# A change to a kernel

A Trainium2 kernel in Tile for eight cores. Each change is traced through the code before it is run; then its result is given, and at the end why.

## The inputs

From the reference program:

~~~python
D_MODEL = 1024
BATCH = 1
SEQ = 1024
DEPTH = 1
CHUNK = 64
Q_BLOCK = 128
A_HEADS = 8
A_HEAD_DIM = 64
A_WIDTH = A_HEADS * A_HEAD_DIM
IDX_HEADS = 8
IDX_DIM = 64
TOPK_MAX = 256
REL_BUCKETS = 32
REL_MAX_DIST = 128
B_WIDTH = 512
CONV_K = 31
PLE_DIM = 256
EPS = 1e-6
IN_SIZES = (A_WIDTH, A_WIDTH, A_WIDTH, A_WIDTH,
            IDX_HEADS * IDX_DIM, IDX_DIM, IDX_HEADS,
            2 * B_WIDTH, B_WIDTH,
            D_MODEL, D_MODEL)
IN_WIDTH = 4 * A_WIDTH + IDX_HEADS * IDX_DIM + IDX_DIM + IDX_HEADS + 3 * B_WIDTH + 2 * D_MODEL
kernel_name = "hybrid_dsa_conformer_gated_block"
_first_inputs = setup_float32
_narrow_inputs = setup_float32
~~~

The reference program's inputs, by name, type and shape, before any split over the cores:

~~~text
x: bfloat16 [1, 1024, 1024]
p: bfloat16 [1, 1, 1024, 256]
norm_in_g: bfloat16 [1, 1024]
w_in: bfloat16 [1, 1024, 6216]
conv_w: bfloat16 [1, 31, 1, 512]
conv_b: bfloat16 [1, 512]
conv_ln_g: bfloat16 [1, 512]
conv_ln_b: bfloat16 [1, 512]
w_branch_a: bfloat16 [1, 512, 1024]
w_branch_b: bfloat16 [1, 512, 1024]
w_out: bfloat16 [1, 1024, 1024]
ple_norm_g: bfloat16 [1, 1024]
w_ple_gate: bfloat16 [1, 1024, 1024]
w_ple_proj: bfloat16 [1, 256, 1024]
rel_bias: bfloat16 [32, 8]
final_norm_g: bfloat16 [1024]
~~~

## The kernel

This version passes the check below.

~~~python
import numpy as np
import ml_dtypes
import concourse.bass as bass
from concourse import mybir
from concourse.replica_groups import get_cc_xor_peer_info
ALL = ("core_a", "core_b", "hbm")
BF = mybir.dt.bfloat16
FH = mybir.dt.float16
F32 = mybir.dt.float32
ACTF = mybir.ActivationFunctionType
ALU = mybir.AluOpType
AX = mybir.AxisListType
GROUPS = [list(range(8))]
BIG = 1.0e30
NT = 16
TOPK = 256.0
def input_shard_spec():
    return {"x": (None, ALL, None), "p": (None, None, ALL, None)}
def _bucket_onehot():
    import math
    rel = np.arange(384) - 255
    half, max_exact = 16, 8
    base = np.where(rel > 0, half, 0)
    n = np.abs(rel)
    nf = np.maximum(n, 1).astype(np.float32)
    large = max_exact + (
        np.log(nf / np.float32(max_exact)).astype(np.float32)
        / np.float32(math.log(128 / max_exact))
        * np.float32(half - max_exact)
    ).astype(np.int32)
    large = np.minimum(large, half - 1)
    b = base + np.where(n < max_exact, n, large)
    oh = np.zeros((32, 384), np.float32)
    oh[b, np.arange(384)] = 1.0
    oh[15] -= 1.0
    return oh.astype(ml_dtypes.bfloat16)
def kernel(tc, ins, outs):
    nc = tc.nc
    x, p, w_in = ins["x"], ins["p"], ins["w_in"]
    out = outs[0]
    V, S, G, T, Q = nc.vector, nc.scalar, nc.gpsimd, nc.tensor, nc.sync
    bf = lambda a: np.ascontiguousarray(a.astype(ml_dtypes.bfloat16))
    c_onehot = nc.inline_tensor(_bucket_onehot(), name="c_onehot")
    c_mask = nc.inline_tensor(
        bf(np.where(np.arange(1792) < 896, -BIG, 0.0)[None, :]), name="c_mask")
    pw2 = (1.0 + 2.0**-12) * (2.0 ** -np.arange(1, NT + 2))
    c_pow2 = nc.inline_tensor(np.tile(pw2.astype(np.float32), (128, 1)), name="c_pow2")
    with (
        tc.sbuf_pool(name="c", bufs=1) as C,
        tc.psum_pool(name="ps", bufs=4) as PS,
        tc.psum_pool(name="pb", bufs=2) as PB,
        tc.psum_pool(name="pa", bufs=1) as PA,
        tc.tile_pool(name="dr", bufs=1, space=bass.MemoryType.DRAM) as DR,
    ):
        def ps(shape, dt=F32):
            return PS.tile(shape, dt, name="psf", tag="psf")
        def pb_(shape, dt=F32):
            return PB.tile(shape, dt, name="psb", tag="psb")
        xo = C.tile([128, 1024], BF, name="xo")
        Q.dma_start(out=xo[:], in_=x[0, :, :])
        pid = nc.sync.partition_id()
        pidv = nc.vector.partition_id()
        pida = nc.scalar.partition_id()
        g8 = C.tile([8, 128], BF, name="g8")
        Q.dma_start(out=g8[:], in_=ins["norm_in_g"][0, :].rearrange("(k p) -> k p", p=128))
        w_kw = C.tile([128, 8, 72], BF, name="w_kw")
        kp = lambda ap: ap.rearrange("(k p) c -> p k c", p=128)
        Q.dma_start(out=w_kw[:], in_=kp(w_in[0, :, 2560:2632]))
        kT = C.tile([64, 8, 1024], FH, name="kT")
        w_qi = C.tile([128, 8, 512], BF, name="w_qi", tag="w_qi")
        Q.dma_start(out=w_qi[:], in_=kp(w_in[0, :, 2048:2560]))
        def shard(dst, c0, n):
            Q.dma_start(out=dst, in_=kp(w_in[0, :, bass.ds(pid * n + c0, n)]))
        w_kv = C.tile([128, 8, 128], BF, name="w_kv")
        shard(w_kv[:, :, 0:64], 512, 64)
        shard(w_kv[:, :, 64:128], 1024, 64)
        cw = C.tile([33, 128], BF, name="cw")
        G.memset(cw[:], 0.0)
        for b in range(2):
            Q.dma_start(out=cw[1 - b : 32 - b, b * 64 : b * 64 + 64], in_=ins["conv_w"][0, :, 0, bass.ds(pid * 64, 64)])
            Q.dma_start(out=cw[32:33, b * 64 : b * 64 + 64], in_=ins["conv_b"][0:1, bass.ds(pid * 64, 64)])
        maskb = C.tile([128, 1024], BF, name="maskb")
        Q.dma_start(out=maskb[:, 0:896], in_=c_mask[0:1, bass.ds(pid * 128, 896)].to_broadcast([128, 896]))
        pow2 = C.tile([128, NT + 1], F32, name="pow2")
        Q.dma_start(out=pow2[:], in_=c_pow2[:, :])
        onehot = C.tile([32, 384], BF, name="onehot")
        Q.dma_start(out=onehot[:], in_=c_onehot[:, :])
        rb = C.tile([32, 8], BF, name="rb")
        Q.dma_start(out=rb[:], in_=ins["rel_bias"][:, :])
        dum = C.tile([128, 512], FH, name="dum")
        G.memset(dum[:], 0.0)
        mhalf = C.tile([128, 1], F32, name="mhalf")
        V.memset(mhalf[:], -0.5)
        ones = C.tile([128, 128], BF, name="ones")
        V.memset(ones[:], 1.0)
        ident = C.tile([128, 128], BF, name="ident")
        G.affine_select(ident[:], ones[:], pattern=[[-1, 128]], compare_op=ALU.is_equal, fill=0.0,
                        base=0, channel_multiplier=1)
        identh = C.tile([128, 128], FH, name="identh")
        V.tensor_copy(identh[:], ident[:])
        flip = C.tile([128, 128], BF, name="flip")
        G.affine_select(flip[:], ones[:], pattern=[[1, 128]], compare_op=ALU.is_equal, fill=0.0,
                        base=-127, channel_multiplier=1)
        V.memset(maskb[:, 896:1024], 0.0)
        V.memset(maskb[0:64, 960:1024], -BIG)
        acc = PA.tile([128, 1024], F32, name="acc", tag="acc")
        for _ in range(8):
            T.matmul(acc[:, 0:512], dum[:, 0:128], dum[:], start=True, stop=True)
        kix2 = C.tile([64, 16, 128], FH, name="kix2")
        hTall = C.tile([128, 8, 8, 128], FH, name="hTall")
        vv = C.tile([128, 8, 8, 66], FH, name="vv")
        crecv = C.tile([128, 8, 64], FH, name="crecv")
        grb = C.tile([128, 8, 256], FH, name="grb")
        gra = C.tile([128, 8, 128], FH, name="gra")
        cc_cm = tc.collective(
            replica_groups=GROUPS,
            shared_outs=[kix2[:], hTall[:], kT[:], vv[:], crecv[:], grb[:], gra[:]], sems=7)
        cc = cc_cm.__enter__()
        junk = C.tile([128, 1024], BF, name="junk")
        junka = C.tile([128, 1024], BF, name="junka")
        ss2 = C.tile([128, 2], F32, name="ss2")
        S.activation(junka[:, 0:512], xo[:, 0:512], ACTF.Square, accum_out=ss2[:, 0:1])
        V.tensor_tensor_reduce(junk[:, 512:1024], xo[:, 512:1024], xo[:, 512:1024], 1.0, 0.0,
                               ALU.mult, ALU.add, ss2[:, 1:2])
        ms = C.tile([128, 1], F32, name="ms")
        V.tensor_tensor(ms[:], ss2[:, 0:1], ss2[:, 1:2], ALU.add)
        V.tensor_scalar(ms[:], ms[:], 1.0 / 1024, 1e-6, ALU.mult, ALU.add)
        r_o = C.tile([128, 1], F32, name="r_o")
        G.tensor_tensor(r_o[:], ms[:], mhalf[:], ALU.pow)
        gT = C.tile([128, 8], F32, name="gT")
        pg = ps([128, 8], BF)
        T.transpose(pg[:], g8[:], ident[0:8, 0:8])
        S.copy(gT[:], pg[:])
        hn = C.tile([128, 1024], FH, name="hn")
        hT = C.tile([128, 8, 128], FH, name="hT")
        for half in range(2):
            sl = slice(half * 512, half * 512 + 512)
            V.tensor_scalar(hn[:, sl], xo[:, sl], r_o[:], None, ALU.mult)
            pt = ps([128, 4, 128], FH)
            for k in range(4):
                kk = half * 4 + k
                T.transpose(pt[:, k, :], hn[:, kk * 128 : kk * 128 + 128], identh[:])
            if half == 0:
                V.tensor_tensor(hT[:, 0:4, :], pt[:], gT[:, 0:4].unsqueeze(2).to_broadcast([128, 4, 128]), ALU.mult)
            else:
                for k in range(4):
                    S.mul(hT[:, 4 + k, :], pt[:, k, :], gT[:, 4 + k : 5 + k])
        for _ in range(2):
            T.matmul(acc[:, 0:512], hT[:, 0, :], dum[:], start=True, stop=True)
        pk = ps([64, 128])
        for k in range(8):
            T.matmul(pk[:], w_kw[:, k, 0:64], hT[:, k, :], start=(k == 0), stop=(k == 7))
        kix_my = C.tile([64, 128], FH, name="kix_my")
        V.tensor_copy(kix_my[:], pk[:])
        for d in range(2):
            with tc.high_priority():
                cc.remote_dma_broadcast_einops(kix2[:, d * 8 : d * 8 + 8, :], kix_my[:], remote_sem=cc.sems[0],
                                               repeat="R p f -> S p R f")
        cc.wait_inc(cc.sems[0], 32, acquire=[kix2[:]])
        with tc.high_priority():
            cc.remote_dma_broadcast_einops(hTall[:], hT[:], remote_sem=cc.sems[1], repeat="R p k f -> S p R k f")
        cc.wait_inc(cc.sems[1], 16, acquire=[hTall[:]])
        pw = ps([128, 8])
        for k in range(8):
            T.matmul(pw[:], hT[:, k, :], w_kw[:, k, 64:72], start=(k == 0), stop=(k == 7))
        wabs = C.tile([128, 8], F32, name="wabs")
        S.activation(wabs[:], pw[:], ACTF.Abs)
        wsg = C.tile([128, 8], F32, name="wsg")
        V.tensor_scalar(wsg[:], pw[:], 0.0, 2.0, ALU.is_ge, ALU.mult)
        V.tensor_scalar(wsg[:], wsg[:], -1.0, None, ALU.add)
        wmx = C.tile([128, 1], F32, name="wmx")
        V.tensor_reduce(wmx[:], wabs[:], AX.X, ALU.max)
        V.tensor_scalar(wmx[:], wmx[:], 1e-30, 64.0, ALU.max, ALU.mult)
        V.reciprocal(wmx[:], wmx[:])
        V.tensor_scalar(wabs[:], wabs[:], wmx[:], None, ALU.mult)
        dsg = C.tile([128, 8, 128], FH, name="dsg")
        for h in range(8):
            V.tensor_scalar(dsg[:, h, :], identh[:], wsg[:, h : h + 1], None, ALU.mult)
        qix = C.tile([128, 4, 128], FH, name="qix")
        for _ in range(2):
            T.matmul(acc[:, 0:512], hT[:, 7, :], dum[:], start=True, stop=True)
        pq = ps([128, 4, 128])
        for m in range(4):
            for k in range(8):
                T.matmul(pq[:, m, :], w_qi[:, k, m * 128 : m * 128 + 128], hT[:, k, :],
                         start=(k == 0), stop=(k == 7))
        S.copy(qix[:, 0:2], pq[:, 0:2])
        V.tensor_copy(qix[:, 2:4], pq[:, 2:4])
        for _ in range(6):
            T.matmul(acc[:, 0:512], qix[:, 0, :], dum[:], start=True, stop=True)
        cwT = C.tile([128, 34], F32, name="cwT")
        pcw = ps([128, 34], BF)
        T.transpose(pcw[:, 0:33], cw[:], ident[0:33, 0:33])
        S.copy(cwT[:, 0:33], pcw[:, 0:33])
        kixr = C.tile([128, 8, 128], FH, name="kixr")
        for n in range(2):
            V.tensor_copy(kixr[0:64, n * 4 : n * 4 + 4], kix2[:, bass.ds(pidv + 1 + 4 * n, 4), :])
            S.copy(kixr[64:128, n * 4 : n * 4 + 4], kix2[:, bass.ds(pida + 1 + 4 * n, 4), :])
        tab = C.tile([8, 384], BF, name="tab")
        pbt = ps([8, 384])
        T.matmul(pbt[:], rb[:], onehot[:], start=True, stop=True)
        S.copy(tab[:], pbt[:])
        tabd = DR.tile([8, 384], BF, name="tabd")
        Q.dma_start(out=tabd[:], in_=tab[:])
        Hk = C.tile([128, 8, 256], BF, name="Hk")
        win = tabd[:, 0:256]
        Q.dma_start(out=Hk[:], in_=bass.AP(win.tensor, win.offset, [[1, 128], [384, 8], [1, 256]]))
        def gate(dst, after):
            G.tensor_copy(dst, after)
        def wload(src, kt, c0, n, name, after, tag=None):
            t = C.tile([128, kt, n], BF, name=name, tag=tag or name)
            if after is not None:
                gate(t[0:1, 0, 0:1], after)
            Q.dma_start(out=t[:], in_=kp(src[0, :, c0 : c0 + n]))
            return t
        g1 = kix2[0:1, 15, 0:1]
        w_gl = C.tile([128, 8, 128], BF, name="w_gl")
        gate(w_gl[0:1, 0, 0:1], g1)
        shard(w_gl[:, :, 0:64], 2632, 64)
        shard(w_gl[:, :, 64:128], 2632 + 512, 64)
        w_q = wload(w_in, 8, 0, 512, "w_q", g1)
        w_gb = C.tile([128, 8, 256], BF, name="w_gb")
        gate(w_gb[0:1, 0, 0:1], g1)
        shard(w_gb[:, :, 0:128], 5192, 128)
        shard(w_gb[:, :, 128:192], 1536, 64)
        shard(w_gb[:, :, 192:256], 3656, 64)
        cwh = C.tile([128, 32], BF, name="cwh")
        gate(cwh[0:1, 0:1], g1)
        G.tensor_scalar(cwh[:], cwT[:, 0:32], 0.5, None, ALU.mult)
        dg = C.tile([128, 32, 64], BF, name="dg")
        for b in range(2):
            G.affine_select(dg[b * 64 : b * 64 + 64], cwh[b * 64 : b * 64 + 64].unsqueeze(2).to_broadcast([64, 32, 64]),
                            pattern=[[0, 32], [-1, 64]], compare_op=ALU.is_equal, fill=0.0, base=0,
                            channel_multiplier=1)
        rl = C.tile([128, 8, 1024], FH, name="rl", tag="big16")
        s = C.tile([128, 1024], F32, name="s")
        hi = C.tile([128, 2], F32, name="hi")
        nlo = C.tile([128, 2], F32, name="nlo")
        pend = []
        def score_sum(n, h):
            sl = slice(n * 512, n * 512 + 512)
            T.matmul(acc[:, sl], dsg[:, h, :], rl[:, h, sl], start=(h == 0), stop=(h == 7))
        for n in range(2):
            sl = slice(n * 512, n * 512 + 512)
            for hp in range(4):
                pds = [(pb_ if (n * 4 + hp) % 3 == 2 else ps)([128, 512]) for _ in range(2)]
                for b in range(2):
                    T.matmul(pds[b][:], qix[b * 64 : b * 64 + 64, hp, :], kixr[b * 64 : b * 64 + 64, n * 4 : n * 4 + 4, :],
                             start=True, stop=True)
                S.activation(rl[:, 2 * hp, sl], pds[0][:], ACTF.Relu, scale=wabs[:, 2 * hp : 2 * hp + 1])
                V.tensor_scalar(rl[:, 2 * hp + 1, sl], pds[1][:], 0.0, wabs[:, 2 * hp + 1 : 2 * hp + 2], ALU.max, ALU.mult)
                pend.append((n, 2 * hp))
                pend.append((n, 2 * hp + 1))
                while len(pend) > 4:
                    score_sum(*pend.pop(0))
            if n == 0:
                continue
            while pend:
                score_sum(*pend.pop(0))
        for n in range(2):
            sl = slice(n * 512, n * 512 + 512)
            V.tensor_tensor_reduce(s[:, sl], acc[:, sl], maskb[:, sl], 1.0, -3e38, ALU.add, ALU.max, hi[:, n : n + 1])
            V.tensor_tensor_reduce(junk[:, sl], maskb[:, sl], acc[:, sl], 1.0, -3e38, ALU.subtract, ALU.max,
                                   nlo[:, n : n + 1])
        with tc.high_priority():
            hi1 = C.tile([128, 1], F32, name="hi1")
            nlo1 = C.tile([128, 1], F32, name="nlo1")
            V.tensor_tensor(hi1[:], hi[:, 0:1], hi[:, 1:2], ALU.max)
            V.tensor_tensor(nlo1[:], nlo[:, 0:1], nlo[:, 1:2], ALU.max)
            rng = C.tile([128, 1], F32, name="rng")
            V.tensor_tensor(rng[:], hi1[:], nlo1[:], ALU.add)
            wid = C.tile([128, NT + 1], F32, name="wid")
            V.tensor_scalar(wid[:], pow2[:], rng[:], None, ALU.mult)
            slk = C.tile([128, 1], F32, name="slk")
            V.scalar_tensor_tensor(slk[:], rng[:], 2.0**-13, nlo1[:], ALU.mult, ALU.add)
            nslk = C.tile([128, 1], F32, name="nslk")
            V.tensor_scalar(nslk[:], slk[:], -1.0, None, ALU.mult)
            one = lambda name: C.tile([128, 1], F32, name=name, bufs=3)
            e = wid[:, 0:1]
            ub = nslk
            for i in range(NT):
                last = i == NT - 1
                c1, e2, ub2 = one("c1"), one("e"), one("ub")
                V.scalar_tensor_tensor(junk[:], s[:], e, ub[:].to_broadcast([128, 1024]), ALU.subtract, ALU.is_ge,
                                       accum_out=c1[:])
                V.scalar_tensor_tensor(ub2[:], e, ub[:], wid[:, i : i + 1] if last else wid[:, i + 1 : i + 2],
                                       ALU.add, ALU.subtract)
                V.tensor_scalar(e2[:], c1[:], TOPK - 0.5, wid[:, i : i + 1], ALU.is_ge, ALU.mult)
                e, ub = e2[:], ub2
            t1 = one("t1")
            V.tensor_tensor(t1[:], e, ub[:], ALU.add)
            M = C.tile([128, 1024], BF, name="M")
            V.tensor_scalar(M[:], s[:], t1[:], BIG, ALU.is_lt, ALU.mult)
        u2 = C.tile([128, 528], BF, name="u2")
        G.memset(u2[:, 0:15], 0.0)
        for n in range(2):
            pu = pb_([128, 512])
            for k in range(8):
                T.matmul(pu[:], w_gl[:, k, :], hTall[:, n * 4 : n * 4 + 4, k, :], start=(k == 0), stop=(k == 7))
            th = C.tile([64, 256, 2], FH, name="th", bufs=2)
            S.activation(th[:], pu[64:128].rearrange("p (a b) -> p a b", b=2), ACTF.Tanh, scale=0.5)
            lin = C.tile([64, 256, 2], FH, name="lin", bufs=2)
            S.copy(lin[:], pu[0:64].rearrange("p (a b) -> p a b", b=2))
            G.tensor_tensor(th[:], th[:], lin[:], ALU.mult)
            for b in range(2):
                G.tensor_tensor(u2[b * 64 : b * 64 + 64, 15 + n * 256 : 271 + n * 256], th[:, :, b], lin[:, :, b], ALU.add)
        kmy = C.tile([64, 16, 128], FH, name="kmy")
        vT = C.tile([64, 8, 128], FH, name="vT")
        vmy = C.tile([128, 16, 66], FH, name="vmy")
        G.memset(vmy[:, :, 64:66], 2.0)
        for n in range(2):
            pp = ps([128, 4, 128])
            for k in range(8):
                T.matmul(pp[:], w_kv[:, k, :], hTall[:, n * 4 : n * 4 + 4, k, :], start=(k == 0), stop=(k == 7))
            S.copy(kmy[:, n * 4 : n * 4 + 4, :], pp[0:64])
            G.tensor_copy(kmy[:, 8 + n * 4 : 12 + n * 4, :], kmy[:, n * 4 : n * 4 + 4, :])
            S.copy(vT[:, n * 4 : n * 4 + 4, :], pp[64:128])
        pv = ps([128, 8, 64], FH)
        for r in range(8):
            T.transpose(pv[:, r, :], vT[:, r, :], identh[0:64, 0:64])
        S.copy(vmy[:, 0:8, 0:64], pv[:])
        G.tensor_copy(vmy[:, 8:16, 0:64], vmy[:, 0:8, 0:64])
        def windows(t, n, step):
            ap = t[:, 1:9, 0:step]
            return bass.AP(ap.tensor, ap.offset, [list(ap.ap[0]), [step, 8], [1, n]])
        with tc.high_priority():
            cc.remote_dma_broadcast_einops(kT[:], windows(kmy, 1024, 128), remote_sem=cc.sems[2],
                                           rearrange="R p S f -> S p R f")
        cc.wait_inc(cc.sems[2], 16, acquire=[kT[:]])
        with tc.high_priority():
            cc.remote_dma_broadcast_einops(vv[:].rearrange("p h a f -> p h (a f)"), windows(vmy, 528, 66),
                                           remote_sem=cc.sems[3], rearrange="R p S f -> S p R f")
        cc.wait_inc(cc.sems[3], 16, acquire=[vv[:]])
        qT = [C.tile([64, 4, 128], FH, name=f"qT{g}") for g in range(2)]
        pq2 = ps([128, 4, 128])
        for m in range(4):
            for k in range(8):
                T.matmul(pq2[:, m, :], w_q[:, k, m * 128 : m * 128 + 128], hT[:, k, :],
                         start=(k == 0), stop=(k == 7))
        for g in range(2):
            for b in range(2):
                S.mul(qT[g][:, b:4:2, :], pq2[b * 64 : b * 64 + 64, 2 * g : 2 * g + 2, :], 0.125)
        Lb = C.tile([128, 8, 1024], FH, name="Lb", tag="big16")
        def logits(h):
            for n in range(2):
                pl = ps([128, 512])
                T.matmul(pl[:], qT[h // 4][:, h % 4, :], kT[:, h, n * 512 : n * 512 + 512],
                         start=True, stop=(n == 0))
                if n == 1:
                    T.matmul(pl[:, 256:512], flip[:], Hk[:, h, :], start=False, stop=True)
                S.mul(Lb[:, h, n * 512 : n * 512 + 512], pl[:], -1.0)
        def bload(name, n, after, tag=None):
            t = C.tile([128, n], BF, name="b_" + name, tag=tag or "b_" + name)
            if after is not None:
                gate(t[0:1, 0:1], after)
            src = ins[name]
            src = src[0:1, :] if len(src.shape) == 2 else src[None, :]
            Q.dma_start(out=t[:], in_=src.to_broadcast([128, n]))
            return t
        def transpose_to(src, n, name, alloc):
            d = C.tile([128, n, 128], FH, name=name, tag={"mT": "hT", "h2T": "kixr"}.get(name, name))
            for a in range(0, n, 4):
                pt = alloc([128, 4, 128], FH)
                for k in range(4):
                    T.transpose(pt[:, k, :], src[:, (a + k) * 128 : (a + k) * 128 + 128], identh[:])
                (S.copy if a == 0 else V.tensor_copy)(d[:, a : a + 4, :], pt[:])
            return d
        def rowmm(lT, nk, w, n, alloc):
            pm = alloc([128, 512])
            for k in range(nk):
                T.matmul(pm[:], lT(k), w[:, k, n * 512 : n * 512 + 512], start=(k == 0), stop=(k == nk - 1))
            return pm
        pc = pb_([128, 512])
        for d in range(16):
            T.matmul(pc[:], dg[:, 2 * d : 2 * d + 2, :].rearrange("p a c -> p (a c)"), u2[:, d : d + 512],
                     start=(d == 0), stop=(d == 15))
        cT = C.tile([128, 512, 2], FH, name="cT")
        G.memset(cT[:], 0.0)
        for b in range(2):
            S.activation(cT[b * 64 : b * 64 + 64, :, 1 - b], pc[b * 64 : b * 64 + 64], ACTF.Identity,
                         bias=cwT[b * 64 : b * 64 + 64, 32:33])
        fold = C.tile([128, 64], FH, name="fold")
        for b in range(2):
            G.tensor_copy(fold[b * 64 : b * 64 + 64], identh[b * 64 : b * 64 + 64, b * 64 : b * 64 + 64])
        pct = pb_([128, 8, 64])
        for r in range(8):
            T.matmul(pct[:, r, :], cT[:, r * 64 : r * 64 + 64, :].rearrange("p m a -> p (m a)"), fold[:], start=True, stop=True)
        csend = C.tile([128, 8, 64], FH, name="csend")
        S.copy(csend[:], pct[:])
        with tc.high_priority():
            cc.remote_dma_broadcast_einops(crecv[:], csend[:], remote_sem=cc.sems[4],
                                           rearrange="R p S f -> S p R f")
        cc.wait_inc(cc.sems[4], 16, acquire=[crecv[:]])
        g2 = csend[0:1, 7, 0:1]
        ln_g = bload("conv_ln_g", 512, g2)
        ln_b = bload("conv_ln_b", 512, g2)
        w_bb = wload(ins["w_branch_b"], 4, 0, 1024, "w_bb", g2)
        w_ba = wload(ins["w_branch_a"], 4, 0, 1024, "w_ba", g2, "w_qi")
        crf = crecv[:].rearrange("p a b -> p (a b)")
        mean = C.tile([128, 3], F32, name="mean")
        with tc.high_priority():
            S.activation(junka[:, 0:512], crf, ACTF.Identity, accum_out=mean[:, 0:1])
            G.tensor_scalar(mean[:, 1:2], mean[:, 0:1], -1.0 / 512, None, ALU.mult)
            S.activation(junka[:, 512:1024], crf, ACTF.Square, bias=mean[:, 1:2], accum_out=mean[:, 2:3])
            lv = C.tile([128, 1], F32, name="lv")
            G.tensor_scalar(lv[:], mean[:, 2:3], 1.0 / 512, 1e-6, ALU.mult, ALU.add)
            lr = C.tile([128, 1], F32, name="lr")
            G.tensor_tensor(lr[:], lv[:], mhalf[:], ALU.pow)
            nml = C.tile([128, 1], F32, name="nml")
            G.tensor_tensor(nml[:], lr[:], mean[:, 1:2], ALU.mult)
            cs = C.tile([128, 512], F32, name="cs", tag="hn")
            S.activation(cs[:], crf, ACTF.Identity, bias=nml[:], scale=lr[:])
            G.tensor_tensor(cs[:], cs[:], ln_g[:], ALU.mult)
            G.tensor_tensor(cs[:], cs[:], ln_b[:], ALU.add)
            tcs = C.tile([128, 512], FH, name="tcs")
            S.activation(tcs[:], cs[:], ACTF.Tanh, scale=0.5)
            G.tensor_scalar(tcs[:], tcs[:], 1.0, 0.25, ALU.add, ALU.mult)
            G.tensor_tensor(cs[:], tcs[:], cs[:], ALU.mult)
        for h in range(4):
            logits(h)
        gsb = C.tile([128, 8, 256], FH, name="gsb")
        for rp in range(4):
            pgt = pb_([128, 2, 256])
            for r in range(2):
                for k in range(8):
                    T.matmul(pgt[:, r, :], hTall[:, 2 * rp + r, k, :], w_gb[:, k, :], start=(k == 0), stop=(k == 7))
            S.activation(gsb[:, 2 * rp : 2 * rp + 2, 0:128], pgt[:, :, 0:128], ACTF.Tanh, scale=0.5)
            S.copy(gsb[:, 2 * rp : 2 * rp + 2, 128:256], pgt[:, :, 128:256])
        with tc.high_priority():
            cc.remote_dma_broadcast_einops(grb[:], gsb[:], remote_sem=cc.sems[5], rearrange="R p S f -> S p R f")
        cc.wait_inc(cc.sems[5], 16, acquire=[grb[:]])
        for h in range(4, 8):
            logits(h)
        mx = C.tile([128, 8], F32, name="mx")
        PP = C.tile([128, 4, 1024], FH, name="PP", tag="w_q")
        am = C.tile([128, 512], FH, name="am")
        pos = PA.tile([128, 2, 512], F32, name="pos", tag="acc")
        po_of = lambda h: pos[:, h // 4, (h % 4) * 66 : (h % 4) * 66 + 66]
        S.copy(PP[0:1, 0, 0:1], tcs[0:1, 0:1])
        def soft(h):
            Lm = C.tile([128, 1024], F32, name="Lm", bufs=2)
            V.tensor_tensor_reduce(Lm[:], Lb[:, h, :], M[:], 1.0, 3e38, ALU.add, ALU.min, mx[:, h : h + 1])
            S.activation(PP[:, h % 2], Lm[:], ACTF.Exp, bias=mx[:, h : h + 1], scale=-1.0)
        def weigh(h):
            pt = ps([128, 8, 128], FH)
            for jj in range(8):
                T.transpose(pt[:, jj, :], PP[:, h % 2, jj * 128 : jj * 128 + 128], identh[:])
            PT = PP[:, 2 + h % 2].rearrange("p (a b) -> p a b", b=128)
            S.copy(PT[:, 0:3], pt[:, 0:3])
            V.tensor_copy(PT[:, 3:8], pt[:, 3:8])
            for jj in range(8):
                T.matmul(po_of(h), PT[:, jj, :], vv[:, h, jj, :], start=(jj == 0), stop=(jj == 7))
        with tc.high_priority():
            for h in range(9):
                if h < 8:
                    soft(h)
                if h:
                    weigh(h - 1)
        g3 = M[0:1, 0:1]
        w_ga = C.tile([128, 8, 128], BF, name="w_ga")
        gate(w_ga[0:1, 0, 0:1], g3)
        shard(w_ga[:], 4168, 128)
        po = C.tile([128, 256], BF, name="po")
        gate(po[0:1, 0:1], g3)
        Q.dma_start(out=po[:], in_=p[0, 0, :, :])
        w_pp = wload(ins["w_ple_proj"], 2, 0, 1024, "w_pp", g3)
        g_ple = bload("ple_norm_g", 1024, g3, "w_kv")
        w_o = wload(ins["w_out"], 8, 0, 1024, "w_o", grb[0:1, 7, 0:1])
        gsa = C.tile([128, 8, 128], FH, name="gsa")
        for rp in range(2):
            pgt = pb_([128, 4, 128])
            for r in range(4):
                for k in range(8):
                    T.matmul(pgt[:, r, :], hTall[:, 4 * rp + r, k, :], w_ga[:, k, :], start=(k == 0), stop=(k == 7))
            S.activation(gsa[:, 4 * rp : 4 * rp + 4], pgt[:], ACTF.Tanh, scale=0.5)
        with tc.high_priority():
            cc.remote_dma_broadcast_einops(gra[:], gsa[:], remote_sem=cc.sems[6], rearrange="R p S f -> S p R f")
        cc.wait_inc(cc.sems[6], 16, acquire=[gra[:]])
        cc_cm.__exit__(None, None, None)
        w_pg = wload(ins["w_ple_gate"], 8, 0, 1024, "w_pg", None, "hTall")
        g_fin = bload("final_norm_g", 1024, None, "w_gl")
        zab = C.tile([128, 8, 128], FH, name="zab")
        S.activation(zab[:], grb[:, :, 128:256], ACTF.Tanh, scale=0.5)
        za3, zb3 = zab[:, :, 0:64], zab[:, :, 64:128]
        V.scalar_tensor_tensor(za3, za3, 1.0, grb[:, :, 128:192], ALU.add, ALU.mult)
        za = za3
        G.tensor_scalar(zb3, zb3, 1.0, None, ALU.add)
        G.tensor_tensor(zb3, zb3, grb[:, :, 192:256], ALU.mult)
        cz = C.tile([128, 512], FH, name="cz", tag="csend")
        G.tensor_tensor(cz[:].rearrange("p (a b) -> p a b", b=64), cs[:].rearrange("p (a b) -> p a b", b=64), zb3, ALU.mult)
        tga = gra[:]
        tgb = grb[:, :, 0:128]
        czT = transpose_to(cz, 4, "czT", pb_)
        yb = C.tile([128, 8, 128], FH, name="yb")
        for n in range(2):
            sl = slice(n * 4, n * 4 + 4)
            pyb = rowmm(lambda k: czT[:, k, :], 4, w_bb, n, pb_)
            V.scalar_tensor_tensor(yb[:, sl, :], tgb[:, sl, :], 1.0, pyb[:].rearrange("p (a b) -> p a b", b=128),
                                   ALU.add, ALU.mult)
        for g in range(2):
            pog = pos[:, g, 0:264].rearrange("p (h d) -> p h d", d=66)
            rc = C.tile([128, 4], F32, name=f"rc{g}")
            V.reciprocal(rc[:], pog[:, :, 64])
            zz = C.tile([128, 4, 64], F32, name="zz", bufs=2)
            V.tensor_tensor(zz[:], za[:, 4 * g : 4 * g + 4, :], rc[:].unsqueeze(2).to_broadcast([128, 4, 64]), ALU.mult)
            V.tensor_tensor(am[:, g * 256 : g * 256 + 256].rearrange("p (h d) -> p h d", d=64),
                            zz[:], pog[:, :, 0:64], ALU.mult)
        flat = lambda ap: ap.rearrange("p a b -> p (a b)")
        def tr_half(src, d, n):
            pt = ps([128, 4, 128], FH)
            for k in range(4):
                T.transpose(pt[:, k, :], src[:, (n * 4 + k) * 128 : (n * 4 + k) * 128 + 128], identh[:])
            S.copy(d[:, n * 4 : n * 4 + 2, :], pt[:, 0:2])
            V.tensor_copy(d[:, n * 4 + 2 : n * 4 + 4, :], pt[:, 2:4])
        def square_mm(lT, w):
            pm = [ps([128, 512]) for n in range(2)]
            for kh in range(2):
                for n in range(2):
                    for k in range(kh * 4, kh * 4 + 4):
                        T.matmul(pm[n][:], lT[:, k, :], w[:, k, n * 512 : n * 512 + 512], start=(k == 0), stop=(k == 7))
            return pm
        def rstd2(ss, name):
            m_ = C.tile([128, 1], F32, name=name + "m")
            V.tensor_tensor(m_[:], ss[:, 0:1], ss[:, 1:2], ALU.add)
            V.tensor_scalar(m_[:], m_[:], 1.0 / 1024, 1e-6, ALU.mult, ALU.add)
            r = C.tile([128, 1], F32, name=name)
            G.tensor_tensor(r[:], m_[:], mhalf[:], ALU.pow)
            return r
        rs = C.tile([128, 1], F32, name="rs")
        V.tensor_scalar(rs[:], r_o[:], 1.0, None, ALU.min)
        rsi = C.tile([128, 1], F32, name="rsi")
        V.reciprocal(rsi[:], rs[:])
        G.tensor_scalar(rsi[:], rsi[:], 0.5, None, ALU.mult)
        pTt = C.tile([128, 2, 128], BF, name="pTt")
        ptt = pb_([128, 2, 128], BF)
        for k in range(2):
            T.transpose(ptt[:, k, :], po[:, k * 128 : k * 128 + 128], ident[:])
        S.copy(pTt[:], ptt[:])
        e = C.tile([128, 1024], FH, name="e", tag="maskb")
        aT = C.tile([128, 4, 128], FH, name="aT")
        tr_half(am, aT, 0)
        mg = C.tile([128, 1024], FH, name="mg", tag="hn")
        yg = C.tile([128, 8, 128], FH, name="yg", tag="dg")
        mT = C.tile([128, 8, 128], FH, name="mT", tag="hT")
        pyas = [rowmm(lambda k: aT[:, k, :], 4, w_ba, n, ps) for n in range(2)]
        for n in range(2):
            sl = slice(n * 4, n * 4 + 4)
            pya = pyas[n]
            pe_ = rowmm(lambda k: pTt[:, k, :], 2, w_pp, n, pb_)
            V.scalar_tensor_tensor(yg[:, sl, :], tga[:, sl, :], 1.0, pya[:].rearrange("p (a b) -> p a b", b=128), ALU.add, ALU.mult)
            V.tensor_tensor(mg[:, n * 512 : n * 512 + 512], flat(yg[:, sl, :]), flat(yb[:, sl, :]), ALU.add)
            tr_half(mg, mT, n)
            S.mul(e[:, n * 512 : n * 512 + 512], pe_[:], 0.5)
        x2 = C.tile([128, 1024], F32, name="x2", tag="s")
        x2e = C.tile([128, 1024], F32, name="x2e", tag="kmy")
        h2 = C.tile([128, 1024], FH, name="h2", tag="dsg")
        h2T = C.tile([128, 8, 128], FH, name="h2T", tag="kixr")
        ssx = C.tile([128, 2], F32, name="ssx")
        pm = square_mm(mT, w_o)
        for n in range(2):
            sl = slice(n * 512, n * 512 + 512)
            V.scalar_tensor_tensor(x2[:, sl], pm[n][:], 0.5, xo[:, sl], ALU.mult, ALU.add)
            V.scalar_tensor_tensor(h2[:, sl], x2[:, sl], rs[:], g_ple[:, sl], ALU.mult, ALU.mult)
            S.activation(junka[:, sl], x2[:, sl], ACTF.Square, accum_out=ssx[:, n : n + 1])
            tr_half(h2, h2T, n)
            G.tensor_tensor(x2e[:, sl], x2[:, sl], e[:, sl], ALU.add)
        r2 = rstd2(ssx, "r2")
        rt = C.tile([128, 1], F32, name="rt")
        G.tensor_tensor(rt[:], r2[:], rsi[:], ALU.mult)
        tg = C.tile([128, 1024], FH, name="tg", tag="vT")
        x3 = C.tile([128, 1024], F32, name="x3", tag="kix2")
        ssy = C.tile([128, 2], F32, name="ssy")
        pm = square_mm(h2T, w_pg)
        x3g = C.tile([128, 1024], F32, name="x3g", tag="s")
        for n in range(2):
            sl = slice(n * 512, n * 512 + 512)
            S.activation(tg[:, sl], pm[n][:], ACTF.Tanh, scale=rt[:])
            V.tensor_tensor(tg[:, sl], tg[:, sl], e[:, sl], ALU.mult)
            V.tensor_tensor(x3[:, sl], x2e[:, sl], tg[:, sl], ALU.add)
            S.activation(junka[:, sl], x3[:, sl], ACTF.Square, accum_out=ssy[:, n : n + 1])
            V.tensor_tensor(x3g[:, sl], x3[:, sl], g_fin[:, sl], ALU.mult)
        r3 = rstd2(ssy, "r3")
        yo = C.tile([128, 1024], BF, name="yo", tag="M")
        ya = C.tile([128, 8, 1024], BF, name="ya", tag="big16")
        ones_in = lambda mask: bin(mask).count("1")
        with tc.collective(replica_groups=GROUPS, shared_outs=[ya[:]], sems=2) as cc2:
            S.mul(yo[:, 0:512], x3g[:, 0:512], r3[:])
            V.tensor_scalar(yo[:, 512:1024], x3g[:, 512:1024], r3[:], None, ALU.mult)
            for arm in tc.SwitchCoreId([mybir.EngineType.Pool], n=128):
                r = arm.logical % 8
                to = get_cc_xor_peer_info(arm.logical, r)
                for n in range(2):
                    sl = slice(n * 512, n * 512 + 512)
                    cc2.remote_dma(ya[:, r, sl], yo[:, sl], remote_sem=cc2.sems[n], pid=to.peer_pid,
                                   routing_id=to.peer_routing_id, dma_engine_mask=to.peer_dma_mask)
                total = sum(ones_in(get_cc_xor_peer_info(arm.logical + q, q).peer_dma_mask) for q in range(8)) if r == 0 else 0
                for n in range(2):
                    if total:
                        cc2.wait_inc(cc2.sems[n], total, acquire=[ya[:, :, n * 512 : n * 512 + 512]])
        with tc.If(pid == 0):
            for n in range(2):
                sl = slice(n * 512, n * 512 + 512)
                Q.dma_start(out=out[0, :, sl].rearrange("(r p) f -> p r f", p=128), in_=ya[:, :, sl])
~~~

## The check

Each version is built for the chip and then run in the instruction-level simulator with its race detector on. The run must end, and the outputs must be finite and agree with the reference within bounds. A version can fail by a data race, a semaphore race, a deadlock, NaN or inf, wrong values, a read of memory that it has not written, or a refusal by the build. The simulator fills memory that was never written with NaN and refuses most reads of bytes that still belong to an earlier tile. Tile gives a tile its slot at its first write; tiles of one tag take their slots in the order in which the code first writes them, while other ready work may be reordered; a deadlock over slots is found when the kernel is built.

## Change 1, to the kernel above

~~~diff
--- before.py
+++ after.py
@@ -82,11 +82,11 @@
         maskb = C.tile([128, 1024], BF, name="maskb")
         Q.dma_start(out=maskb[:, 0:896], in_=c_mask[0:1, bass.ds(pid * 128, 896)].to_broadcast([128, 896]))
         pow2 = C.tile([128, NT + 1], F32, name="pow2")
-        Q.dma_start(out=pow2[:], in_=c_pow2[:, :])
+        S.dma_start(out=pow2[:], in_=c_pow2[:, :])
         onehot = C.tile([32, 384], BF, name="onehot")
-        Q.dma_start(out=onehot[:], in_=c_onehot[:, :])
+        S.dma_start(out=onehot[:], in_=c_onehot[:, :])
         rb = C.tile([32, 8], BF, name="rb")
-        Q.dma_start(out=rb[:], in_=ins["rel_bias"][:, :])
+        S.dma_start(out=rb[:], in_=ins["rel_bias"][:, :])
         dum = C.tile([128, 512], FH, name="dum")
         G.memset(dum[:], 0.0)
         mhalf = C.tile([128, 1], F32, name="mhalf")
@@ -391,7 +391,7 @@
             cc.remote_dma_broadcast_einops(crecv[:], csend[:], remote_sem=cc.sems[4],
                                            rearrange="R p S f -> S p R f")
         cc.wait_inc(cc.sems[4], 16, acquire=[crecv[:]])
-        g2 = csend[0:1, 7, 0:1]
+        g2 = crecv[0:1, 7, 0:1]
         ln_g = bload("conv_ln_g", 512, g2)
         ln_b = bload("conv_ln_b", 512, g2)
         w_bb = wload(ins["w_branch_b"], 4, 0, 1024, "w_bb", g2)
@@ -456,7 +456,9 @@
                     soft(h)
                 if h:
                     weigh(h - 1)
-        g3 = M[0:1, 0:1]
+        g3t = C.tile([1, 1], BF, name="g3t")
+        G.tensor_tensor(g3t[:], M[0:1, 0:1], crecv[0:1, 7, 0:1], ALU.min)
+        g3 = g3t[:]
         w_ga = C.tile([128, 8, 128], BF, name="w_ga")
         gate(w_ga[0:1, 0, 0:1], g3)
         shard(w_ga[:], 4168, 128)
~~~

### Trace

1. The diff, hunk by hunk.
 - Hunk 1: the loads of `pow2` [128,17] F32, `onehot` [32,384] BF and `rb` [32,8] BF are issued from `S` instead of `Q`. Destinations, sources and tags stay the same.
 - Hunk 2: `g2` changes from `csend[0:1, 7, 0:1]` to `crecv[0:1, 7, 0:1]`. It feeds the gates of `ln_g`, `ln_b`, `w_bb` and `w_ba` (tag `w_qi`).
 - Hunk 3: a new tile `g3t` [1,1] BF is written by a Pool `tensor_tensor` min of `M[0:1, 0:1]` and `crecv[0:1, 7, 0:1]`. `g3` becomes `g3t[:]`, feeding the gates of `w_ga`, `po`, `w_pp` and `g_ple` (tag `w_kv`).

2. Hunk 1, legality. Can the ACT queue issue these? They are plain copies with equal dtypes (F32 to F32, BF to BF), neither accumulating nor casting. The Trainium skill's DMA page makes a plain DMA from ACT an HWDGE one, like one from SP. Descriptor counts are small: 128 rows of 68 bytes, 32 rows of 768 bytes, 32 rows of 16 bytes. All are far below 65,535.

3. Hunk 1, order. Does any reader rely on SP queue order? The readers are `T.matmul(pbt[:], rb[:], onehot[:], ...)` and `V.tensor_scalar(wid[:], pow2[:], rng[:], ...)`. Each reads a tile that the DMA writes, so a tracked read-after-write dependency supplies a semaphore wait. The three tiles have their own tags and are first written here, so there is no earlier owner. Closed.

4. Hunk 2, who writes the byte? Block 7 of `crecv` comes from a peer through `cc.remote_dma_broadcast_einops(crecv[:], csend[:], remote_sem=cc.sems[4], ...)`. Then `cc.wait_inc(cc.sems[4], 16, acquire=[crecv[:]])` follows, and `g2` is formed on the next line. The gates therefore read after the acquire in program order, as tracked readers of `crecv`. The full region [128,8,64] is acquired, which includes partition 0, block 7, column 0.

5. Hunk 2, deadlock question: Pool now waits in the gates for a peer's data. Does any core hold its own send behind such a gate? The send needs `csend`, written by `S.copy(csend[:], pct[:])` from `pct`, `cT`, `fold`, `dg` and `u2`. None of those reads `ln_g`, `ln_b`, `w_bb` or `w_ba`. The send also precedes the wait in the code and has high priority. All cores run the same order, so each posts send 4 before stalling. Sends 5 and 6 come later, and nobody needs them in order to finish wait 4. The LN Pool operations, for example `G.tensor_scalar(mean[:, 1:2], ...)`, already depend on `crecv` through `mean`. No cycle appears.

6. Hunk 2, slots. `w_ba` takes the `w_qi` slot at its gate; the former tile's last readers are the `pq` matmuls, long before and independent of `crecv`. `csend` loses four readers; its slot passes to `cz`, written later by Pool. Was a gate protecting the slot until the send finished reading? No: the send itself is an accessor of `csend`, and the release depends on all accessors. The gates only read one element and implied nothing about the send's completion.

7. Gate data. `gate` copies FP16 into BF at `t[0:1, 0:1]` or `t[0:1, 0, 0:1]`, and the load then overwrites the whole tile, a tracked write after write. The value never reaches a result.

8. Hunk 3, operands. `G.tensor_tensor` reads BF and FP16 in SBUF and writes BF in SBUF; no PSUM operand, and everything starts at partition 0. Mixed dtypes already occur in `G.tensor_tensor(cs[:], cs[:], ln_g[:], ALU.mult)`. `M` is 0 or `BIG`, `crecv` is finite, and min is finite.

9. Hunk 3, order. `M` is written by `V.tensor_scalar(M[:], s[:], t1[:], BIG, ...)` before; `crecv` is acquired before. `g3t` is written on the line before its first reader. `M` later yields its slot to `yo`, after all readers. `crecv` has no tag successor, and the read comes before `cc_cm.__exit__`. Send 6 depends on `w_ga`, hence on `g3t`, hence on wait 4, which every core satisfies first. No loop.

10. Space. Adding all SBUF tags at their largest gives about 208,400 bytes per partition, plus a little over 1 KiB of padding on the small tiles if it is 32 bytes each. The usable size is about 208 KiB. `g3t` needs 2 bytes, 32 when padded, so it fits.

11. Weighing. Nothing was found that fails. The riskiest new access is the Pool read of `crecv[0:1, 7, 0:1]`, bytes written by a peer; `cc.wait_inc(cc.sems[4], 16, acquire=[crecv[:]])` closes it. Later prefetching costs only time. A pass is forecast, with a small residue for scheduling around the blocked Pool queue.

Verdict before the run: it passes the check (chance of passing: 92 in 100).

### Result

The version was refused by the build.

~~~text
AssertionError: tensor_tensor on nc.gpsimd: min with in0 dt.bfloat16, in1 dt.float16 and out dt.bfloat16 has no Pool-engine datapath: with a floating-point out the Pool engine runs only pow, or add, subtract and mult on floating-point inputs (neuron-cc: NCC_IBIR766 "the Pool engine only supports pow/add/subtract/mult for float TensorTensor", or NCC_IXCG966 / NCC_IXCG083 when in0 is a 32- or 64-bit integer); use nc.vector.tensor_tensor
~~~

## Trying a fix

The message rejects the instruction written as `G.tensor_tensor(g3t[:], M[0:1, 0:1], crecv[0:1, 7, 0:1], ALU.min)`: in0 bfloat16 is `M`, in1 float16 is `crecv`, out bfloat16 is `g3t`. With a floating-point output the Pool engine runs only pow, or add, subtract and mult on floating-point inputs. The third hunk brought the `min`. Step 8 compared it with an `ALU.mult` line, which settles mixed dtypes but not the operation. The other printed `G.tensor_tensor` calls use pow, mult or add, so the slip stands once. The repair has to combine both bytes on Pool with a permitted operation and stay finite. `ALU.mult` does so: `M` is 0 or 1e30, and the gated value is overwritten by each load. Changing the operation keeps the gate on Pool and adds no work to the Vector queue.

~~~diff
--- before.py
+++ after.py
@@ -458,5 +458,5 @@
                     weigh(h - 1)
         g3t = C.tile([1, 1], BF, name="g3t")
-        G.tensor_tensor(g3t[:], M[0:1, 0:1], crecv[0:1, 7, 0:1], ALU.min)
+        G.tensor_tensor(g3t[:], M[0:1, 0:1], crecv[0:1, 7, 0:1], ALU.mult)
         g3 = g3t[:]
         w_ga = C.tile([128, 8, 128], BF, name="w_ga")
~~~

`ALU.mult` on floating-point inputs is among the operations the message allows, and `G.tensor_tensor(th[:], ...)` already uses it on Pool. The product is 0 or about 1e30 times a finite FP16 value, which stays far below the bfloat16 limit for convolution outputs. Both reads remain tracked and `g3t` keeps its size. What remains is a second fault in the moved loads or the later gates that the build refusal hid; none shows in the code. Chance of passing: 90 in 100.

The patched version passed the check.

The run confirms that the build accepts `ALU.mult` here and that the whole version, with the moved loads and later gates, passes the check; it was not run on a chip. No run tested the other hunks alone. The patch cures the fault: both operands stay, so the gates still follow `M` and `crecv`. Nothing of the change is given up, and no other printed line needs mending. The repair did not have to stay on Pool: the message itself names `nc.vector.tensor_tensor`, which was not tried.

## Why change 1 failed

The rule that decides the case is the build's own: a Pool `tensor_tensor` with a floating-point output has a datapath for pow, and for add, subtract and mult on floating-point inputs. It comes from the message. Before the change these lines were safe because `g3` was the slice `M[0:1, 0:1]` itself: the gates read it through `G.tensor_copy`, and no arithmetic operation on Pool was needed to join two sources.

The value of the product does not matter. `g3t` serves to order the gates, and each gated element is overwritten by the load that follows.

On a chip. The build refuses this version, so no program exists and nothing reaches a chip.

The trace in hindsight. Step 8 went wrong. It checked dtype mixing, memory and start partition, and cited `G.tensor_tensor(cs[:], cs[:], ln_g[:], ALU.mult)` as precedent, but assumed that `ALU.min` was legal on this engine. The printed code gave a warning: every `G.tensor_tensor` in the passing kernel uses `ALU.pow`, `ALU.mult` or `ALU.add`, while `ALU.min` and `ALU.max` appear only on `V`. That pattern does not prove the rule, but it marked the operation as an untested part of the new instruction. Step 11 inherited the error: it named the read of `crecv` as the riskiest new access and forecast a pass.

Step 10 holds: the printed SBUF tiles, each tag at its largest, add up to about 208,400 bytes per partition, and the patched version keeps `g3t` and passed.

The ordering arguments of steps 3, 5 and 9 are not contradicted, since the patched version keeps those lines and passed.

To carry over. When a change adds a Pool `tensor_tensor`, check the ALU operation itself together with the dtypes: with a floating-point output, the message allows only pow, or add, subtract and mult on floating-point inputs. A precedent with another operation does not cover it.
